# A change to a kernel

A Trainium2 kernel in raw Bass. Each change is traced through the code before it is run; then its result is given, and at the end why.

## The inputs

From the reference program:

~~~python
D_MODEL = 1024
BATCH = 1
SEQ = 1024
DEPTH = 2
DEC_BATCH = 1
DEC_SEQ = 32
PAST_LEN = 1024
CHUNK = 64
QBLOCK = 128
D_MIX = D_MODEL
M_HEADS = 8
M_DK = 64
M_DV = 64
M_WIDTH = M_HEADS * M_DV
A_HEADS = 8
NOPE_DIM = 64
ROPE_DIM = 32
V_DIM = 64
A_WIDTH = A_HEADS * V_DIM
Q_RANK = 256
KV_RANK = 256
ROPE_THETA = 10000.0
D_FF = -(-8 * D_MODEL // (3 * 256)) * 256
RMS_EPS = 1e-6
F_BIAS_INIT = 3.0
ATTN_SCALE = (NOPE_DIM + ROPE_DIM) ** -0.5
IN_SIZES = (M_HEADS * M_DK, M_HEADS * M_DK, M_WIDTH, M_WIDTH, 2 * M_HEADS, Q_RANK, KV_RANK, ROPE_DIM)
D_IN = 2 * M_HEADS * M_DK + 2 * M_WIDTH + 2 * M_HEADS + Q_RANK + KV_RANK + ROPE_DIM
kernel_name = "hymba_mlstm_mla_streaming_step"
_drawn_inputs = setup_inputs
def setup_inputs(seed: int = 0) -> dict:
    key = jax.random.key(seed)
    ks = jax.random.split(key, 24)
    f32 = jnp.float32
    def nrm(k, shape, scale):
        return jax.random.normal(k, shape, f32) * scale
    def gain(k, shape):
        return 1.0 + 0.05 * jax.random.normal(k, shape, f32)
    b_gates = jnp.concatenate([nrm(ks[8], (DEPTH, M_HEADS), 0.1),
                               F_BIAS_INIT + nrm(ks[9], (DEPTH, M_HEADS), 0.5)], axis=-1)
    return {
        "x_prompt": nrm(ks[0], (BATCH, SEQ, D_MODEL), 1.0),
        "x_sample": nrm(ks[1], (DEC_BATCH, DEC_SEQ, D_MODEL), 1.0),
        "cache_ckv": nrm(ks[2], (DEPTH, DEC_BATCH, PAST_LEN, KV_RANK), 1.0),
        "cache_krope": nrm(ks[3], (DEPTH, DEC_BATCH, PAST_LEN, ROPE_DIM), 1.0),
        "state_mlstm_C": nrm(ks[4], (DEPTH, DEC_BATCH, M_HEADS, M_DK, M_DV), 0.5),
        "state_mlstm_n": nrm(ks[5], (DEPTH, DEC_BATCH, M_HEADS, M_DK), 0.5),
        "state_mlstm_m": nrm(ks[6], (DEPTH, DEC_BATCH, M_HEADS), 1.0),
        "g_pre_mix": gain(ks[10], (DEPTH, D_MODEL)),
        "g_post_mix": gain(ks[11], (DEPTH, D_MODEL)),
        "g_pre_ffn": gain(ks[12], (DEPTH, D_MODEL)),
        "g_post_ffn": gain(ks[13], (DEPTH, D_MODEL)),
        "w_in": nrm(ks[7], (DEPTH, D_MODEL, D_IN), D_MODEL ** -0.5),
        "b_gates": b_gates,
        "g_mlstm_head": gain(ks[14], (DEPTH, M_WIDTH)),
        "g_q_norm": gain(ks[15], (DEPTH, Q_RANK)),
        "w_uq": nrm(ks[16], (DEPTH, Q_RANK, A_HEADS * (NOPE_DIM + ROPE_DIM)), Q_RANK ** -0.5),
        "g_kv_norm": gain(ks[17], (DEPTH, KV_RANK)),
        "w_ukv": nrm(ks[18], (DEPTH, KV_RANK, A_HEADS * (NOPE_DIM + V_DIM)), KV_RANK ** -0.5),
        "w_out": nrm(ks[19], (DEPTH, D_MIX, D_MODEL), D_MIX ** -0.5),
        "w_ffn_in": nrm(ks[20], (DEPTH, D_MODEL, 2 * D_FF), D_MODEL ** -0.5),
        "w_ffn_out": nrm(ks[21], (DEPTH, D_FF, D_MODEL), D_FF ** -0.5),
    }
def setup_inputs(seed=0):
    import zlib
    import numpy as np
    out = dict(_drawn_inputs(seed))
    spreads = {}
    factors = {'g_q_norm': 4.183}
    for name, (base, spread) in spreads.items():
        noise = np.random.default_rng([zlib.crc32(name.encode()), seed]).standard_normal(out[name].shape)
        drawn = base * np.exp(spread * noise) if base else spread * noise
        out[name] = jnp.asarray(drawn.astype(out[name].dtype))
    for name, factor in factors.items():
        out[name] = (out[name] * factor).astype(out[name].dtype)
    return out
~~~

## The kernel

This version passes the check below. Parts that the changes do not touch are left out, as marked.

~~~python
from contextlib import ExitStack
import concourse.bass as bass
from concourse import mybir
F32 = mybir.dt.float32
F32R = mybir.dt.float32r
ALU = mybir.AluOpType
ACT = mybir.ActivationFunctionType
AX = mybir.AxisListType.X
P = 128
D = 1024
KT = D // P
SEQ, DEC, PAST = 1024, 32, 1024
T = SEQ + DEC
# ... lines 14 to 16 left out
HEADS, HD = 8, 64
PAIRS = HEADS // 2
# ... lines 19 to 24 left out
TP = CH * P
CG = 3
KEYS = T + PAST
HB = HD + 1
# ... lines 29 to 31 left out
SCALE = float(96) ** -0.5
NEG = -1e30
COL_Q, COL_K, COL_V, COL_O, COL_G = 0, 512, 1024, 1536, 2048
# ... lines 35 to 53 stand in the diff
MAX_BLOCKS = [(_i, _k, min(_k + BANK, (_i + 1) * P)) for _i in range(SEQ // P) for _k in range(0, (_i + 1) * P, BANK)]
NM = len(MAX_BLOCKS)
def encoder_step(nc, a, o):
    with ExitStack() as ctx:
# ... lines 58 to 61 left out
        def home(name, col, cols, dt=F32, rows=P):
            return nc.alloc_sbuf_tensor_at(name, [rows, cols], dt, offset=base + 4 * col)
# ... lines 64 to 68 left out
        def sem(name):
            return ctx.enter_context(nc.semaphore(name))
        X = sb("residual", KT * T)
        Y = sb("branch", KT * T)
        STAGE = place[0]
        HH, HL = sb("act_hi", KT * T, F32R), sb("act_lo", KT * T, F32R)
# ... lines 75 to 83 left out
        UROW = sb("b_minus_m", TP, rows=8)
        TRIG = home("trig", UCOL, T)[64:128, :]
        IDN = sb("identity", P)
# ... lines 87 to 100 left out
        PS = ctx.enter_context(nc.psum_tensor("acc", [P, 8 * BANK], F32))
        x_spill = nc.dram_tensor("x_spill", [P, KT * T], F32, kind="Internal").ap()
        def bank(b, w, rows=(0, P), off=0):
            return PS[rows[0]:rows[1], b * BANK + off:b * BANK + off + w]
        def pset(s, rows=(0, P)):
            return PS[rows[0]:rows[1], 3 * s * BANK:3 * (s + 1) * BANK].rearrange("p (n c) -> p n c", n=3)[:, :, 0:TG]
        def by(ap, n):
            return ap.rearrange("p (n c) -> p n c", n=n)
# ... lines 109 to 114 left out
        def yt(k):
            return Y[:, k * T:(k + 1) * T]
        QT, KTT, VT, OM = X[:, 0:TP], X[:, TP:2 * TP], X[:, 2 * TP:3 * TP], X[:, 3 * TP:3 * TP + T]
# ... lines 118 to 121 left out
        def cs(c, rows=(0, P), cols=(0, 2 * HB)):
# ... lines 123 to 126 left out
        QTS = (QT, Y[:, 4 * T:4 * T + TP])
        KTS = (KTT, Y[:, 4 * T + TP:4 * T + 2 * TP])
# ... lines 129 to 136 left out
        CQH, CQL = home("cq_hi", STAGE, 2 * T, F32R), home("cq_lo", STAGE + 2 * T, 2 * T, F32R)
        CKH, CKL = home("ckv_hi", STAGE + 4 * T, 2 * T, F32R), home("ckv_lo", STAGE + 6 * T, 2 * T, F32R)
        HEAD0, HEAD1 = STAGE + 8 * T, STAGE + 8 * T + 4 * SEQ
        QH = [home(f"q_hi{i}", c, SEQ, F32R) for i, c in enumerate((HEAD0, HEAD1))]
        QL = [home(f"q_lo{i}", c + SEQ, SEQ, F32R) for i, c in enumerate((HEAD0, HEAD1))]
        KH = [home(f"k_hi{i}", c + 2 * SEQ, SEQ, F32R) for i, c in enumerate((HEAD0, HEAD1))]
        KL = [home(f"k_lo{i}", c + 3 * SEQ, SEQ, F32R) for i, c in enumerate((HEAD0, HEAD1))]
        NAT, QA = home("latent_rows", HEAD1, CH * 288), home("sample_absorbed", HEAD1 + CH * 288, 512)
        OCH, OCL = home("sample_latent_hi", HEAD1 + CH * 288, 512, F32R), home("sample_latent_lo", HEAD1 + CH * 288 + 512, 512, F32R)
        CKN = home("cache_krope_rows", HEAD1 + 4 * SEQ, 256)
# ... lines 147 to 154 stand in the diff
        KRF = Y[64:96, 6 * T:6 * T + KEYS]
        KRRAW = 7 * T
        VN = X[:, 0:8 * 768]
# ... lines 158 to 166 left out
        slab_free = [sem(f"slab_free{i}") for i in range(3)]
        tile_done = sem("tile_done")
        emptied = [sem("set_emptied0"), sem("set_emptied1")]
        x_ready, x_spilled, x_back = sem("x_ready"), sem("x_spilled"), sem("x_back")
        in_turned, in_taken = sem("in_turned"), sem("in_taken")
# ... lines 172 to 178 stand in the diff
        mixer_cleared = sem("mixer_cleared")
        state_loaded, state_stored, states_ready = sem("state_loaded"), sem("state_stored"), sem("states_ready")
        chain_done, vx_tail, kv_turned, vx_ready, kw_ready, upd_ready = sem("chain_done"), sem("vx_tail"), sem("kv_turned"), sem("vx_ready"), sem("kw_ready"), sem("upd_ready")
        u_split, u_ready, pt_ready = sem("u_split"), sem("u_ready"), sem("pt_ready")
# ... lines 183 to 185 left out
        cache_loaded, rows_known = sem("cache_loaded"), sem("rows_known")
# ... lines 187 to 213 left out
        def _(sp):
# ... lines 215 to 219 left out
            def slab(l, slot, use, source):
                sp.wait_ge(raw_free[slot], l * RAW_USES[slot] + use + 1)
# ... lines 222 to 224 left out
                sp.dma_start(dst, source).then_inc(raw_landed[slot], 16)
            for l in range(LAYERS):
                one = bass.ds(l, 1)
                sp.wait_ge(raw_free[0], l * RAW_USES[0] + 1)
                g = RAW[:, 0:SLAB].rearrange("p (k c) -> p k c", k=KT)
                for dst, src, n in ((0, COL_G, 8), (32, COL_G + 8, 8), (64, COL_KR, 32), (96, COL_KR + 16, 16), (112, COL_KR, 16)):
                    sp.dma_start(g[:, :, dst:dst + n], w_in[one, :, :, src:src + n].rearrange("l p k c -> (l p) k c")).then_inc(gate_raw_landed, 16)
                def pair_slab(p, i):
                    col = (COL_Q, COL_K, COL_V, COL_O)[i]
                    slab(l, i % 2, RAW_PAIRS[i % 2] + 2 * p + i // 2, w_in[one, :, :, bass.ds(p * P + col, P)])
                def latent_slab(i):
                    slab(l, i % 2, RAW_LATENT[i % 2] + i // 2, w_in[one, :, :, COL_CQ + i * P:COL_CQ + (i + 1) * P])
                def store_states(p):
                    for cn, nn, c in (("C_prompt", "n_prompt", 8), ("C_sample", "n_sample", 9)):
                        for h in range(2):
                            r, j = (64 * h, 64 * h + 64), HB * h
                            sp.dma_start(o[cn][one, 0, bass.ds(2 * p + h, 1), :, :].rearrange("l h d e -> (l h d) e"), cs(c, r, (j, j + HD)))\
# ... lines 242 to 248 stand in the diff
                        pair_slab(p + 1, i)
                    sp.wait_ge(chain_done, l * PAIRS + p + 1)
                    pair_slab(p + 1, 3)
# ... lines 252 to 254 left out
                sp.wait_ge(chain_done, (l + 1) * PAIRS)
                latent_slab(3)
                store_states(PAIRS - 1)
                for k in range(2):
                    sp.wait_ge(raw_free[k], l * RAW_USES[k] + RAW_UQ[k] + 1)
                    hs = RAW[:, k * SLAB:(k + 1) * SLAB].rearrange("p (h c) -> p h c", h=HEADS)
                    for dst, src, n in ((0, 0, 96), (96, 80, 16), (112, 64, 16)):
                        sp.dma_start(hs[:, :, dst:dst + n], w_uq[one, :, k, :, src:src + n].rearrange("l p h c -> (l p) h c")).then_inc(uq_landed[k], 16)
# ... lines 263 to 287 left out
        def _(pool):
# ... lines 289 to 291 left out
            def split(l, slot, use, landed, count, to=None, to_use=None):
                to, to_use = (slot, use) if to is None else (to, to_use)
                pool.wait_ge(landed, count)
                pool.wait_ge(slab_free[to], l * SPLIT_USES[to] + to_use + 1)
                raw = RAW[:, slot * SLAB:(slot + 1) * SLAB]
                hi, lo = slab_parts(to, 0, SLAB)
                pool.tensor_tensor(hi, raw, ONES[:, 0:1].broadcast_to([P, SLAB]), ALU.mult)
                pool.drain()
                pool.tensor_tensor(lo, raw, hi, ALU.subtract).then_inc(slab_ready[to], 1)
# ... lines 301 to 318 stand in the diff
                pool.wait_ge(csq_added, l * 2 + 1)
                pool.tensor_tensor(W2[64:128, T:2 * T], Y[64:128, KRRAW:KRRAW + T], TRIG, ALU.mult).then_inc(kr_mul, 1)
                pool.drain()
                wide = lambda t: t.rearrange("p (s h c) -> p s h c", s=2, h=HEADS)
                for k in range(2):
                    pool.wait_ge(raw_landed[k], (l * RAW_PLAIN + RAW_UKV[k] - (2 - k) + 1) * 16)
                    for e in range(2):
                        raw = RAW[:, k * SLAB:(k + 1) * SLAB].rearrange("p (h s c) -> p s h c", s=2, h=HEADS)[:, e]
                        hi, lo = wide(WKH[:, k * SLAB:(k + 1) * SLAB])[:, e], wide(WKL[:, k * SLAB:(k + 1) * SLAB])[:, e]
                        pool.tensor_tensor(hi, raw, ONES[:, 0:1].unsqueeze(2).broadcast_to([P, HEADS, HD]), ALU.mult)
# ... lines 329 to 348 left out
                def lo_parts(h):
                    hd = l * HEADS + h
                    pool.wait_ge(qhi_ready, hd + 1)
                    pool.tensor_tensor(QL[h % 2][0:96], QF, QH[h % 2][0:96], ALU.subtract).then_inc(q_split, 1)
                    pool.drain()
                    pool.wait_ge(khi_ready, hd + 1)
                    pool.tensor_tensor(KL[h % 2][0:64], KF[h % 2], KH[h % 2][0:64], ALU.subtract).then_inc(k_split, 1)
# ... lines 356 to 371 left out
                with pool.Fori(0, KT // 2) as m:
                    for i in range(2):
# ... lines 374 to 380 stand in the diff
                        to, use = FFN_STEPS[i]
                        plain_split(l, slot, (u1 if slot else u0 + 1) + 3 * g + i // 2, 2 - slot, to, use + 2 * g)
                for i, (to, use) in enumerate(FFN_LAST):
                    slot = (i + 1) % 2
                    plain_split(l, slot, (u1 if slot else u0 + 1) + 3 * (FG - 1) + i // 2, 2 - slot, to, use)
        @block.tensor
        def _(pe):
# ... lines 388 to 391 left out
            def wait_slab(l, slot, use):
                pe.wait_ge(slab_ready[slot], l * SPLIT_USES[slot] + use + 1)
            def wait_set(l, s, use):
                pe.wait_ge(emptied[s], l * SET_USES[s] + use + 1)
            def product_step(l, slot, slot_use, s, set_use, k, frees=()):
                frees = list(frees)
                if k == 0:
                    wait_slab(l, slot, slot_use)
                    wait_set(l, s, set_use)
                wh, wl = slab_parts(slot, k * P, (k + 1) * P)
                for n in range(NG):
                    x = slice(k * T + n * TG, k * T + (n + 1) * TG)
                    out = bank(3 * s + n, TG)
                    mm = pe.matmul(out, wh, HH[:, x], start=k == 0, stop=False)
                    if k == 0 and frees:
                        mm.then_inc(slab_free[frees.pop(0)], 1)
                    pe.matmul(out, wl, HH[:, x], start=False, stop=False)
                    mm = pe.matmul(out, wh, HL[:, x], start=False, stop=k == KT - 1)
                return mm
            def product(l, slot, slot_use, s, set_use, frees=(), ready=None):
                for k in range(KT):
                    if ready is not None:
# ... lines 414 to 426 stand in the diff
                    mm = pe.matmul(bank(n, TG), ONES[:, :], total[:, n * TG:(n + 1) * TG], start=True, stop=True)
                mm.then_inc(ms_ready, 1)
# ... lines 429 to 436 left out
            for c in range(CH):
# ... lines 438 to 441 left out
                for k in range(KT):
                    src = Y[:, c * D + k * P:c * D + (k + 1) * P] if c < CH - 1 else W2[0:DEC, k * P:(k + 1) * P]
                    mm = pe.transpose(bank(2 * (c % 4), w, off=k * P), src, IDN[0:w, 0:w])
                mm.then_inc(in_turned, 1)
# ... lines 446 to 454 stand in the diff
                        mm = product_step(l, i % 2, SLAB_PAIRS[i % 2] + 2 * p + i // 2, 0, SET_PAIRS + 4 * p + i, k,
                                          frees=(1 - i % 2,) if i else ())
                        if k == KT - 1:
                            mm.then_inc(tile_done, 1)
                def mlstm(p, par):
                    u = l * PAIRS + p
                    pe.wait_ge(mout_done, u * 3 + 1)
                    wait_set(l, 0, SET_PAIRS + 4 * p + 3)
# ... lines 463 to 467 left out
                    pe.transpose(bank(7, P, off=P), KTS[par][:, last], IDN[:, :]).then_inc(kv_turned, 1)
                    for c in range(CH - 1):
                        mm = pe.transpose(PS[:, 5 * BANK + c * P:5 * BANK + (c + 1) * P], KTS[par][:, c * P:(c + 1) * P], IDN[:, :])
                    mm.then_inc(kv_turned, 1)
                    fill(p + 1, 0, 3)
# ... lines 473 to 477 left out
                    mm.then_inc(upd_ready, 1)
                    fill(p + 1, 3, 6)
# ... lines 480 to 488 stand in the diff
                    pe.wait_ge(states_ready, u + 1)
                    u_rows(0)
                    for g in range(3):
# ... lines 492 to 517 left out
                        fill(p + 1, f + 4, f + 8)
                        pe.wait_ge(hn_ready, n + 1)
                        for c in range(CG):
                            mm = pe.transpose(bank(6, P, off=c * P), HBUF[:, c * P:(c + 1) * P], IDN[:, :])
# ... lines 522 to 535 stand in the diff
                mlstm(1, 1)
                mlstm(2, 0)
                mlstm(PAIRS - 1, 1)
                pe.wait_ge(mout_done, l * PAIRS * 3 + PAIRS * 3 + 1)
                mean_square(l, 1, csq_added, l * 2 + 1)
                pe.wait_ge(cache_loaded, (l + 1) * 32)
                for kt in range(2):
                    for t in range(8):
                        mm = pe.transpose(PS[:, 3 * BANK + (kt * 8 + t) * P:3 * BANK + (kt * 8 + t + 1) * P],
                                          CN[:, t * 256 + kt * P:t * 256 + (kt + 1) * P], IDN[:, :])
# ... lines 546 to 563 left out
                def q_head(h):
# ... lines 565 to 569 left out
                    if h == HEADS - 1:
                        pe.drain().then_inc(slab_free[0], 1)
                        pe.drain().then_inc(slab_free[1], 1)
# ... lines 573 to 585 left out
                def turn_max(h, b):
                    pe.wait_ge(max_ready, l * HEADS + h + 1)
                    pe.transpose(bank(b, P, (0, 16)), MAXT[:, :], IDN[:, :]).then_inc(m_turned, 1)
                pe.wait_ge(kr_full, l + 1)
                pe.wait_ge(lat_ready, l * 4 + 2)
                wait_slab(l, 0, SLAB_UQ[0])
                wait_slab(l, 1, SLAB_UQ[1])
# ... lines 593 to 600 left out
                for c in range(CH):
# ... lines 602 to 607 left out
                    pe.transpose(bank(b, ROPE, (0, w), 2 * P), KRF[:, c * P:c * P + w], IDN[64:96, 64:96]).then_inc(nat_turned, 1)
# ... lines 609 to 661 left out
                for k in range(2):
                    for t in range(9):
                        w = P if t < 8 else DEC
                        rows = CN[:, t * 256 + k * P:t * 256 + (k + 1) * P] if t < 8 else NAT[0:DEC, 8 * 288 + k * P:8 * 288 + (k + 1) * P]
# ... lines 666 to 727 left out
                with pe.Fori(0, KT // 2) as m:
                    product(l, 0, SLAB_OUT[0] + m, 0, SET_OUT[0] + m, ready=lambda k: pe.wait_ge(mix_ready, l * KT + k + 1)).then_inc(tile_done, 1)
                    product(l, 1, SLAB_OUT[1] + m, 1, SET_OUT[1] + m, frees=(0,)).then_inc(tile_done, 1)
                    pe.drain().then_inc(slab_free[1], 1)
                mean_square(l, 3, sq_added, l * SUMS + SUMS_OF[2])
                sum_squares(l, 2)
                def inner(step, s, set_use, frees, ready=None):
                    slot, use = step
                    product(l, slot, use, s, set_use, frees, ready).then_inc(tile_done, 1)
                def outer(g, slots, s0, set_uses, frees):
                    for slot, use in slots:
                        wait_slab(l, slot, use)
                    pe.wait_ge(ff_ready, (l * FG + g + 1) * 2)
                    for m in range(KT):
                        s = (s0 + m) % 2
                        wait_set(l, s, set_uses[s] + m // 2)
                        for j in range(2):
                            wh, wl = slab_parts(slots[j][0], m * P, (m + 1) * P)
                            for n in range(NG):
# ... lines 747 to 749 left out
                                if m == j == n == 0:
                                    mm.then_inc(slab_free[frees], 1)
                                pe.matmul(out, wl, RH[:, x], start=False, stop=False)
                                mm = pe.matmul(out, wh, RL[:, x], start=False, stop=j == 1)
                        mm.then_inc(tile_done, 1)
# ... lines 755 to 771 stand in the diff
                mean_square(l, 5, sq_added, l * SUMS + SUMS_OF[4])
            pe.wait_ge(x_ready, (LAYERS + 1) * KT)
            for c in range(CH):
# ... lines 775 to 777 left out
                for k in range(KT):
                    mm = pe.transpose(bank(2 * (c % 4), P, (0, w), k * P), X[:, k * T + c * P:k * T + c * P + w], IDN[:, :])
                mm.then_inc(out_turned, 1)
        @block.scalar
        def _(act):
            def square(l, i, k, src):
                act.activation(W2[:, (k % 2) * T:(k % 2 + 1) * T], src, ACT.Square).then_inc(sq_ready, 1)
            def squares_of_x(l, i, ready):
                for k in range(KT):
                    act.wait_ge(ready, l * KT + k + 1)
# ... lines 788 to 790 left out
            def rstd(l, i, width, out=RS):
# ... lines 792 to 794 left out
                act.activation(out[:, 0:T], out[:, 0:T], ACT.Exp, scale=-0.5).then_inc(rs_ready, 1)
            def hi_of_h(l, i):
                for k in range(KT):
                    act.wait_ge(scaled, l * 2 * KT + i * KT + k + 1)
                    act.activation(HH[:, k * T:(k + 1) * T], yt(k), ACT.Copy).then_inc(hi_ready, 1)
            act.dma_start(IDN[:, :], a["identity"]).then_inc(const_loaded, 16)
# ... lines 801 to 830 left out
            with act.Fori(0, LAYERS) as l:
                one = bass.ds(l, 1)
# ... lines 833 to 840 stand in the diff
                    for i in range(a // KT, b // KT):
                        act.wait_ge(tile_done, l * TILES + TILE_PAIRS + 4 * p + i + 1)
                        if isinstance(p, int) and p == PAIRS:
                            dst, func, scale = X[:, i * T:(i + 1) * T], ACT.Copy, 1.0
                        else:
                            dst, func, scale = ((QTS[par], ACT.Copy, 1.0), (KTS[par], ACT.Copy, HD ** -0.5), (VT, ACT.Copy, 1.0),
                                                (OMS[par], ACT.Sigmoid, 1.0))[i]
                        act.activation(by(dst[:, 0:T], 3), pset(0), func, scale=scale).then_inc(emptied[0], 1)
                act.wait_ge(f_ready, l + 1)
                act.activation(gt(3, 0, T), gt(2, 0, T), ACT.Exp)
# ... lines 851 to 857 stand in the diff
                act.activation(X[32:40, G4:G4 + TP], gt(4), ACT.Exp).then_inc(gate_exps, 1)
                act.activation(X[64:72, G4:G4 + TP], gt(2), ACT.Exp, scale=-1.0).then_inc(gate_exps, 1)
                act.activation(X[96:104, G4:G4 + TP], gt(0), ACT.Copy).then_inc(gate_exps, 1)
                with nc.allow_non_contiguous_dma("last m of each head"):
                    act.dma_start(o["m_prompt"][one, 0, :].rearrange("l h -> h l"), SMALL[0:8, 7:8], allow_slow_non_contiguous=True).then_inc(m_stored, 16)
                    act.dma_start(o["m_sample"][one, 0, :].rearrange("l h -> h l"), SMALL[0:8, 8:9], allow_slow_non_contiguous=True).then_inc(m_stored, 16)
                def mlstm(p, par):
                    u = l * PAIRS + p
# ... lines 866 to 869 left out
                    act.activation(vx[:, CH - 1:CH], bank(7, P).rearrange("p (c h e) -> p c h e", c=1, h=2), ACT.Copy).then_inc(vx_tail, 1)
                    act.activation(vx[:, 0:CH - 1], PS[:, 3 * BANK:5 * BANK].rearrange("p (c h e) -> p c h e", c=CH - 1, h=2), ACT.Copy).then_inc(vx_ready, 1)
# ... lines 872 to 889 left out
                    for g in range(3):
                        n = u * 3 + g
                        f = 6 + 8 * g
                        fill(p + 1, 1 - par, f, f + 4)
# ... lines 894 to 896 left out
                        act.activation(SMALL[:, 48:54], SMALL[:, 48:54], ACT.Ln, bias=CONST[:, 0:1], scale=1.0 / HD)
                        act.drain()
# ... lines 899 to 905 stand in the diff
                mlstm(PAIRS - 1, 1)
                act.wait_ge(mout_done, (l + 1) * PAIRS * 3 + 1)
                act.dma_start(CKN[:, :].rearrange("p (t c) -> p t c", t=8),
                              a["cache_krope"][one, 0, :, :].rearrange("l (t p) c -> p (l t) c", p=P)).then_inc(cache_loaded, 16)
# ... lines 910 to 916 left out
                act.activation(CT.rearrange("p (k c) -> p k c", k=2)[:, :, DEC:T], by(PS[:, 3 * BANK:7 * BANK], 2), ACT.Copy).then_inc(cache_taken, 1)
                for i in range(2):
                    if i == 1:
                        rstd(l, 2, RANK, LRS[1])
                    for j in range(2):
                        act.wait_ge(lat_scaled, l * 4 + 2 * i + j + 1)
                        act.activation((CQH, CKH)[i][:, j * T:(j + 1) * T], X[:, (2 * i + j) * T:(2 * i + j + 1) * T], ACT.Copy).then_inc(lat_hi, 1)
                act.wait_ge(wuk_turned, l + 1)
                act.activation(WUKT, PS[0:64, 3 * BANK:7 * BANK], ACT.Copy).then_inc(wuk_taken, 1)
                act.wait_ge(state_stored, (l + 1) * PAIRS * 128 + 16)
                def q_nope_part(h):
# ... lines 928 to 931 left out
                    act.activation(QF[0:64], PS[0:64, 0:SEQ], ACT.Copy).then_inc(q_nope, 1)
                def q_hi_part(h):
                    act.drain()
                    act.wait_ge(qf_ready, l * HEADS + h + 1)
                    act.activation(QH[h % 2][0:96], QF, ACT.Copy).then_inc(qhi_ready, 1)
                def k_hi_part(h):
                    act.wait_ge(kf_ready, l * HEADS + h + 1)
                    act.activation(KH[h % 2][0:64], KF[h % 2], ACT.Copy).then_inc(khi_ready, 1)
                q_nope_part(0)
                act.wait_ge(sq_proj, l + 1)
                act.activation(QS[0:64, :], bank(2, 256, (0, 64)), ACT.Copy).then_inc(sq_nope, 1)
                act.wait_ge(kr_full, l + 1)
                act.activation(KH[0][64:96], KRF[:, 0:SEQ], ACT.Copy).then_inc(krope_hi, 1)
                for c in range(CH):
                    w = P if c < CH - 1 else DEC
                    act.wait_ge(nat_turned, l * CH + c + 1)
                    act.activation(NAT[0:w, c * 288:(c + 1) * 288], bank(3 + c % 4, 288, (0, w)), ACT.Copy).then_inc(nat_staged, 1)
                q_hi_part(0)
                act.wait_ge(nat_staged, (l + 1) * CH)
                rows = NAT[:, 0:(CH - 1) * 288].rearrange("p (c e) -> p c e", c=CH - 1)
                last = (CH - 1) * 288
                act.dma_start(o["new_ckv_prompt"][one, 0, :, :].rearrange("l (c t) e -> t (l c) e", t=P), rows[:, :, 0:RANK]).then_inc(nat_stored, 16)
                act.dma_start(o["new_krope_prompt"][one, 0, :, :].rearrange("l (c t) e -> t (l c) e", t=P), rows[:, :, RANK:288]).then_inc(nat_stored, 16)
                act.dma_start(o["new_ckv_sample"][one, 0, :, :].rearrange("l t c -> (l t) c"), NAT[0:DEC, last:last + RANK]).then_inc(nat_stored, 16)
                act.dma_start(o["new_krope_sample"][one, 0, :, :].rearrange("l t c -> (l t) c"), NAT[0:DEC, last + RANK:last + 288]).then_inc(nat_stored, 16)
# ... lines 957 to 959 left out
                for kt in range(0, 8, 2):
# ... lines 961 to 963 left out
                    act.activation(v4[:, kt, :, 128:192], src[:, :, 1], ACT.Copy).then_inc(v_even, 1)
# ... lines 965 to 971 left out
                act.activation(PT9[0:DEC, P:2 * P], bank(2, P, (0, DEC)), ACT.Copy).then_inc(pt_second, 1)
                act.wait_ge(ss_mixed, l + 1)
                act.activation(OCH[:, :], bank(7, 512), ACT.Copy).then_inc(oc_hi, 1)
# ... lines 975 to 981 left out
                for h in range(HEADS):
                    hd, n = l * HEADS + h, h + 1
                    for b in range(NB):
# ... lines 985 to 988 left out
                        act.activation(PR[b % 4][:, 0:q1 - q0], bank(3 + b % 3, q1 - q0), ACT.Exp, scale=SCALE).then_inc(p_exp, 1)
# ... lines 990 to 993 left out
                        if n == 1 and b == 3:
                            act.wait_ge(attn_out, l + 1)
                            act.wait_ge(nat_stored, (l + 1) * 64)
                            act.activation(KH[1][64:96], KRF[:, 0:SEQ], ACT.Copy).then_inc(krope_hi, 1)
# ... lines 998 to 1007 left out
                for k in range(KT):
                    act.activation(HH[:, k * T:(k + 1) * T], yt(k), ACT.Copy).then_inc(mix_hi, 1)
                with act.Fori(0, KT // 2) as m:
                    for i in range(2):
                        act.wait_ge(emptied[i], l * SET_USES[i] + SET_OUT[i] + m + 2)
# ... lines 1013 to 1018 left out
                act.wait_ge(tile_done, l * TILES + TILE_FFN + 1)
                act.activation(by(W2[:, 0:T], 3), pset(0), ACT.Silu).then_inc(emptied[0], 1)
                with act.Fori(0, FG - 1) as g:
                    base = l * TILES + TILE_FFN + 12 * g
                    act.wait_ge(tile_done, base + 3)
                    act.wait_ge(ff_ready, (l * FG + g) * 2 + 1)
                    act.activation(by(W2[:, T:2 * T], 3), pset(0), ACT.Silu).then_inc(emptied[0], 1)
                    act.wait_ge(tile_done, base + 5)
                    act.activation(by(W2[:, 0:T], 3), pset(0), ACT.Silu).then_inc(emptied[0], 1)
                act.wait_ge(tile_done, l * TILES + TILE_FFN + 12 * (FG - 1) + 3)
                act.wait_ge(ff_ready, (l * FG + FG - 1) * 2 + 1)
                act.activation(by(W2[:, T:2 * T], 3), pset(0), ACT.Silu).then_inc(emptied[0], 1)
                act.preload_act_table_set("natural_log_exp_and_others")
                for m in range(KT):
                    s = m % 2
                    act.wait_ge(emptied[s], (l + 1) * SET_USES[s] + 1 - (KT // 2 - 1 - m // 2))
# ... lines 1035 to 1045 left out
            act.wait_ge(state_stored, 16 + 128 * PAIRS * LAYERS)
            act.wait_ge(nat_stored, 64 * LAYERS)
        @block.vector
        def _(dve):
            def add_square(l, i, k, n):
                dve.drain()
                dve.wait_ge(sq_ready, (l * 4 + i) * KT + k + 1)
                dve.tensor_tensor(SS[:, :], SS[:, :], W2[:, n * T:(n + 1) * T], ALU.add).then_inc(sq_added, 1)
            def normed(l, i, norm):
# ... lines 1055 to 1063 stand in the diff
                       .then_inc(scaled, 1)
                    if k >= 1:
                        lo(k - 1)
                lo(KT - 1)
            def residual(l, norm, gain, signal):
                dve.wait_ge(rs_ready, l * NORMS + norm + 1)
                for k in range(KT):
                    dve.scalar_tensor_tensor(out=yt(k), in0=yt(k), scalar=GN[:, bass.ds((l * 4 + gain) * KT + k, 1)], in1=RS[:, :],
                                             op0=ALU.mult, op1=ALU.mult)
                    dve.drain()
                    dve.tensor_tensor(xt(k), xt(k), yt(k), ALU.add).then_inc(signal, 1)
            for s in range(2):
                dve.memset(SH[:, s * SLAB:(s + 1) * SLAB].bitcast(F32), 0.0).then_inc(slab_free[s], 1)
                dve.memset(RS[:, 32 + 8 * s:40 + 8 * s], 0.0).then_inc(emptied[s], 1)
            dve.memset(RH[:, 2 * T:2 * T + SLAB].bitcast(F32), 0.0).then_inc(slab_free[2], 1)
# ... lines 1079 to 1099 left out
            with dve.Fori(0, LAYERS) as l:
# ... lines 1101 to 1104 left out
                dve.wait_ge(tile_done, l * TILES + 1)
# ... lines 1106 to 1108 left out
                dve.tensor_copy(g3(1), pset(0, (32, 40))).then_inc(emptied[0], 1)
# ... lines 1110 to 1132 left out
                dve.tensor_tensor(gt(0), gt(0), gt(3), ALU.subtract)
                dve.drain()
                dve.tensor_copy(SMALL[0:8, 21:28], SMALL[0:8, 0:7])
                dve.tensor_tensor(SMALL[0:8, 10:19], SMALL[0:8, 10:19], SMALL[0:8, 0:9], ALU.subtract)
                dve.drain()
                dve.tensor_tensor(SMALL[0:8, 30:39], SMALL[0:8, 10:19], SMALL[0:8, 20:29], ALU.add)
                c9 = lambda ap: ap.rearrange("p (c t) -> p c t", c=CH)
                over = lambda ap: ap.unsqueeze(2).broadcast_to([8, CH, P])
                dve.tensor_tensor(c9(gt(1)), c9(UROW[:, :]), over(SMALL[0:8, 20:29]), ALU.add)
# ... lines 1142 to 1152 stand in the diff
                dve.tensor_copy(DEC_ALL[:, :], bank(6, PAIRS * CH))
                dve.drain()
                dve.memset(SMALL[0:8, 60:61], 0.0).then_inc(gates_ready, 1)
                for t in (*QTS, *KTS, VT):
                    dve.memset(t[:, T:TP], 0.0)
# ... lines 1158 to 1162 left out
                def mlstm(p, par):
# ... lines 1164 to 1173 left out
                    dve.tensor_tensor(kw[:, CH - 1:CH], bank(7, P, off=P).rearrange("p (c h e) -> p c h e", c=1, h=2),
                                      per_token(1, CH - 1, CH, HD), ALU.mult).then_inc(kw_ready, 1)
                    dve.wait_ge(upd_ready, u + 1)
                    dve.wait_ge(state_stored, u * 128 + 16)
                    dve.tensor_tensor(X[:, C0 + 2 * HB:C0 + 10 * 2 * HB].rearrange("p (g c e) -> p g c e", g=3, c=3),
                                      PS[:, 3 * BANK:6 * BANK].rearrange("p (g r) -> p g r", g=3)[:, :, 0:6 * HB].rearrange("p g (c e) -> p g c e", c=3),
                                      BM[:, :].unsqueeze(1).unsqueeze(1).broadcast_to([P, 3, 3, 2 * HB]), ALU.mult).then_inc(states_ready, 1)
# ... lines 1181 to 1190 left out
                    for g in range(3):
# ... lines 1192 to 1216 left out
                        dve.tensor_reduce(SMALL[:, 48:54], SQ.rearrange("p (c e) -> p c e", c=6), AX, ALU.add).then_inc(ms_head, 1)
# ... lines 1218 to 1289 left out
                dve.tensor_tensor(QS[64:96, :], W2[64:96, T:T + 256], W2[96:128, T:T + 256], ALU.add).then_inc(sq_rope, 1)
# ... lines 1291 to 1319 left out
                dve.tensor_tensor(OCL[:, :], bank(7, 512), OCH[:, :], ALU.subtract).then_inc(oc_lo, 1)
# ... lines 1321 to 1347 left out
                for k in range(KT):
                    dve.wait_ge(mix_hi, l * KT + k + 1)
                    dve.tensor_tensor(HL[:, k * T:(k + 1) * T], yt(k), HH[:, k * T:(k + 1) * T], ALU.subtract).then_inc(mix_ready, 1)
                dve.memset(SS[:, :], 0.0)
                dve.drain()
                with dve.Fori(0, KT // 2) as m:
                    for i in range(2):
                        dve.wait_ge(tile_done, l * TILES + TILE_OUT + 2 * m + i + 1)
                        dve.tensor_copy(by(Y[:, bass.ds((2 * m + i) * T, T)], 3), pset(i)).then_inc(emptied[i], 1)
                        add_square(l, 1, 2 * m + i, i)
                dve.wait_ge(x_back, (l + 1) * 16)
                residual(l, 3, 1, mid_ready)
# ... lines 1360 to 1366 stand in the diff
                    w, f = slice(j * T, (j + 1) * T), slice(j * T, (j + 1) * T)
                    dve.wait_ge(tile_done, tile + 1)
                    dve.wait_ge(emptied[0], gate_emptied)
                    dve.tensor_tensor(by(W2[:, w], 3), pset(1), by(W2[:, w], 3), ALU.mult).then_inc(emptied[1], 1)
                    dve.drain()
                    dve.tensor_copy(RH[:, f], W2[:, w])
                    dve.drain()
                    dve.tensor_tensor(RL[:, f], W2[:, w], RH[:, f], ALU.subtract).then_inc(ff_ready, 1)
                def outer(tile, s0, last=False):
                    for m in range(KT):
                        s = (s0 + m) % 2
                        dve.wait_ge(tile_done, tile + m + 1)
                        dve.tensor_tensor(by(yt(m), 3), pset(s), by(yt(m), 3), ALU.add).then_inc(emptied[s], 1)
# ... lines 1380 to 1448 left out
~~~

## The check

Each version is built for the chip and then run in the instruction-level simulator with its race detector on. The run must end, and the outputs must be finite and agree with the reference within bounds. A version can fail by a data race, a semaphore race, a deadlock, NaN or inf, wrong values, a read of memory that it has not written, or a refusal by the build. The simulator fills memory that was never written with NaN and refuses most reads of bytes that still belong to an earlier tile.

## Change 1, to the kernel above

~~~diff
--- before.py
+++ after.py
@@ -35,19 +35,18 @@
 COL_CQ, COL_CKV, COL_KR = 2064, 2320, 2576
 RAW_PAIRS, RAW_LATENT, RAW_UQ, RAW_UKV, RAW_OUT, RAW_FFN = (1, 0), (9, 8), (11, 10), (12, 11), (13, 12), (17, 16)
 RAW_USES, RAW_PLAIN = (50, 49), 48
-SLAB_PAIRS, SLAB_LATENT, SLAB_UQ, SLAB_OUT, SLAB_FFN = (1, 0), (9, 8), (11, 10), (12, 11), (16, 15)
-SPLIT_USES = (38, 37, 22)
-FFN_STEPS = ((1, 15), (2, 0), (0, 17), (1, 16), (2, 1), (0, 18))
-FFN_LAST = ((1, 35), (2, 20), (0, 37), (1, 36), (2, 21))
-SET_PAIRS, SET_OUT, SET_FFN = 1, (21, 0), (25, 4)
-SET_USES = (91, 70)
+SLAB_PAIRS, SLAB_LATENT, SLAB_UQ, SLAB_OUT, SLAB_FFN = (0, 0), (8, 8), (10, 10), (11, 11), (15, 15)
+SPLIT_USES = (37, 37, 23)
+FFN_STEPS = ((1, 15), (2, 1), (0, 16), (1, 16), (2, 2), (0, 17))
+FFN_LAST = ((1, 35), (2, 21), (0, 36), (1, 36), (2, 22))
+SET_PAIRS, SET_OUT, SET_FFN = 0, (20, 1), (24, 5)
+SET_USES = (90, 71)
 TILES = 161
 TILE_PAIRS, TILE_LATENT, TILE_OUT, TILE_FFN = 1, 17, 21, 29
 NORMS = 6
 SUMS = 2 * (KT - 1) + 2 * KT
 SUMS_OF = (0, KT - 1, 2 * KT - 1, 3 * KT - 2, SUMS)
-LO_POOL = (1, 3, 5)
-LO_DVE = (0, 2, 4, 6, 7)
+FIRST_PAIR = ((1, 1, 0), (0, 2, 0), (2, 0, 1), (3, 1, 1))
 KROWS, MROWS = 112, 104
 BLOCKS = [(_kt, _kt * P, 512) for _kt in range(4)] + [(_kt, max(512, _kt * P), SEQ) for _kt in range(8)]
 NB, NHALF = len(BLOCKS), 4
@@ -147,8 +146,8 @@
         W0 = STAGE + 16 * T
         WKH, WKL = home("w_ukv_hi", W0, 2 * SLAB, F32R), home("w_ukv_lo", W0 + 2 * SLAB, 2 * SLAB, F32R)
         CN = home("cache_ckv_rows", W0 + 4 * SLAB, 2048)
-        UHI, ULO = home("u_hi", W0, TP, F32R, 8), home("u_lo", W0 + TP, TP, F32R, 8)
-        IDR, CMR = home("identity_r", W0 + 2 * TP, P, F32R), home("causal_r", W0 + 2 * TP + P, P, F32R)
+        UHL, SPREAD = home("u_hi_lo", W0, TP, F32R, 40), home("spread", W0 + TP, 8, F32R, 40)
+        IDR, CMR = home("identity_r", W0 + TP + 8, P, F32R), home("causal_r", W0 + TP + 8 + P, P, F32R)
         CT = Y[:, 4 * T:6 * T]
         PTT = Y[:, 4 * T:4 * T + 2048]
         QS, PT9 = home("sample_q", N4COL, 256), home("sample_p_new", N4COL, 256)
@@ -172,7 +171,7 @@
         sq_ready, sq_added = sem("sq_ready"), sem("sq_added")
         csq_ready, csq_added = sem("csq_ready"), sem("csq_added")
         ms_ready, rs_ready = sem("ms_ready"), sem("rs_ready")
-        scaled, hi_ready, h_ready, h_ready_pool = sem("scaled"), sem("hi_ready"), sem("h_ready"), sem("h_ready_pool")
+        scaled, hi_ready, h_ready = sem("scaled"), sem("hi_ready"), sem("h_ready")
         f_ready, softplus_ready, args_ready = sem("f_ready"), sem("softplus_ready"), sem("args_ready")
         gate_exps, gate_turned, gates_ready = sem("gate_exps"), sem("gate_turned"), sem("gates_ready")
         m_stored = sem("m_stored")
@@ -242,7 +241,7 @@
                               .then_inc(state_stored, 16)
                             sp.dma_start(o[nn][one, 0, bass.ds(2 * p + h, 1), :].rearrange("l h d -> (l h d)").unsqueeze(1), cs(c, r, (j + HD, j + HB)))\
                               .then_inc(state_stored, 16)
-                for i in range(4):
+                for i, _, _ in FIRST_PAIR:
                     pair_slab(0, i)
                 for p in range(PAIRS - 1):
                     for i in range(3):
@@ -301,18 +300,15 @@
                 pool.drain().then_inc(raw_free[slot], 1)
             def plain_split(l, slot, use, skipped=0, to=None, to_use=None):
                 split(l, slot, use, raw_landed[slot], (l * RAW_PLAIN + use - skipped + 1) * 16, to, to_use)
-            def before_norm(l, i):
-                for k in LO_POOL:
-                    pool.wait_ge(hi_ready, (l * 2 + i) * KT + k + 1)
-                    pool.tensor_tensor(HL[:, k * T:(k + 1) * T], yt(k), HH[:, k * T:(k + 1) * T], ALU.subtract).then_inc(h_ready_pool, 1)
             with pool.Fori(0, LAYERS) as l:
                 split(l, 0, 0, gate_raw_landed, (l + 1) * 16 * 5)
-                before_norm(l, 0)
-                with pool.Fori(0, PAIRS) as p:
+                for i, to, use in FIRST_PAIR:
+                    plain_split(l, i % 2, RAW_PAIRS[i % 2] + i // 2, 1 - i % 2, to, use)
+                with pool.Fori(0, PAIRS - 1) as p:
                     for i in range(4):
-                        plain_split(l, i % 2, RAW_PAIRS[i % 2] + 2 * p + i // 2, 1 - i % 2)
+                        plain_split(l, i % 2, RAW_PAIRS[i % 2] + 2 + 2 * p + i // 2, 1 - i % 2, i % 2, SLAB_PAIRS[i % 2] + 2 + 2 * p + i // 2)
                 for i in range(4):
-                    plain_split(l, i % 2, RAW_LATENT[i % 2] + i // 2, 1 - i % 2)
+                    plain_split(l, i % 2, RAW_LATENT[i % 2] + i // 2, 1 - i % 2, i % 2, SLAB_LATENT[i % 2] + i // 2)
                 for k in range(2):
                     split(l, k, RAW_UQ[k], uq_landed[k], (l + 1) * 48, k, SLAB_UQ[k])
                 pool.wait_ge(tile_done, l * TILES + TILE_OUT)
@@ -374,7 +370,6 @@
                         plain_split(l, i, RAW_OUT[i] + m, 2 - i, i, SLAB_OUT[i] + m)
                 u0, u1 = RAW_FFN
                 plain_split(l, 0, u0, 2, 0, SLAB_FFN[0])
-                before_norm(l, 1)
                 with pool.Fori(0, FG - 1) as g:
                     for i in range(6):
                         slot = (i + 1) % 2
@@ -414,13 +409,8 @@
                         ready(k)
                     mm = product_step(l, slot, slot_use, s, set_use, k, frees)
                 return mm
-            def h_tile(l, i):
-                def wait(k):
-                    if k in LO_POOL:
-                        pe.wait_ge(h_ready_pool, (l * 2 + i) * len(LO_POOL) + LO_POOL.index(k) + 1)
-                    else:
-                        pe.wait_ge(h_ready, (l * 2 + i) * len(LO_DVE) + LO_DVE.index(k) + 1)
-                return wait
+            def wait_tile(l, i, k):
+                pe.wait_ge(h_ready, (l * 2 + i) * KT + k + 1)
             def mean_square(l, i, summed, count, total=SS):
                 pe.wait_ge(summed, count)
                 for n in range(NG):
@@ -446,9 +436,16 @@
             pe.wait_ge(in_taken, CH)
             with pe.Fori(0, LAYERS) as l:
                 sum_squares(l, 0)
-                mm = product(l, 0, 0, 0, 0, ready=h_tile(l, 0))
-                mm.then_inc(tile_done, 1)
+                for k in range(KT):
+                    wait_tile(l, 0, k)
+                    gate = product_step(l, 0, 0, 0, 0, k)
+                    keys = product_step(l, 1, 0, 1, 0, k)
+                gate.then_inc(tile_done, 1)
+                keys.then_inc(tile_done, 1)
                 pe.drain().then_inc(slab_free[0], 1)
+                pe.drain().then_inc(slab_free[1], 1)
+                def first_pair(i, slot, slot_use, set_use, frees):
+                    product(l, slot, slot_use, 0, set_use, frees).then_inc(tile_done, 1)
                 def fill(p, a, b):
                     for t in range(a, b):
                         i, k = t // KT, t % KT
@@ -480,9 +477,7 @@
                     def u_rows(g):
                         t = slice(g * 3 * P, (g + 1) * 3 * P)
                         for h in range(2):
-                            row = IDR[0:8, 2 * p + h:2 * p + h + 1].broadcast_to([8, P])
-                            pe.matmul(bank(3 + h, 3 * P), row, UHI[:, t], start=True, stop=False)
-                            pe.matmul(bank(3 + h, 3 * P), row, ULO[:, t], start=False, stop=False)
+                            pe.matmul(bank(3 + h, 3 * P), SPREAD[:, 2 * p + h:2 * p + h + 1].broadcast_to([40, P]), UHL[:, t], start=True, stop=False)
                             mm = pe.matmul(by(bank(3 + h, 3 * P), 3), IDR[:, :], CMR[:, :].unsqueeze(1).broadcast_to([P, 3, P]), start=False, stop=True)
                         mm.then_inc(u_ready, 1)
                     pe.wait_ge(u_split, l + 1)
@@ -522,14 +517,16 @@
                         mm.then_inc(ht_ready, 1)
                     fill(p + 1, 30, 32)
                     pe.drain().then_inc(slab_free[1], 1)
-                fill(0, 0, 2 * KT)
+                first_pair(0, 2, 0, 1, ())
                 pe.wait_ge(gate_exps, l * 4 + 4)
+                wait_set(l, 1, 1)
                 for c in range(CH):
                     mm = pe.transpose(PS[:, 3 * BANK + c * P:3 * BANK + (c + 1) * P], X[:, G4 + c * P:G4 + (c + 1) * P], IDN[:, :])
                 for j in range(PAIRS):
                     mm = pe.matmul(bank(6, CH, off=j * CH), SEL[:, j * P:(j + 1) * P], SMALL[0:8, 40:40 + CH], start=True, stop=True)
                 mm.then_inc(gate_turned, 1)
-                fill(0, 2 * KT, 4 * KT)
+                first_pair(2, 0, 1, 2, (2,))
+                first_pair(3, 1, 1, 3, (0,))
                 pe.drain().then_inc(slab_free[1], 1)
                 pe.wait_ge(gates_ready, l + 1)
                 mlstm(0, 0)
@@ -755,17 +752,21 @@
                     for slot, _ in slots:
                         pe.drain().then_inc(slab_free[slot], 1)
                 s0, s1 = SET_FFN
-                inner((0, SLAB_FFN[0]), 0, s0, (), h_tile(l, 1))
+                for k in range(KT):
+                    wait_tile(l, 1, k)
+                    gate = product_step(l, 0, SLAB_FFN[0], 0, s0, k)
+                    up = product_step(l, 1, SLAB_FFN[1], 1, s1, k)
+                gate.then_inc(tile_done, 1)
+                up.then_inc(tile_done, 1)
                 pe.drain().then_inc(slab_free[0], 1)
                 with pe.Fori(0, FG - 1) as g:
                     step = [(slot, use + 2 * g) for slot, use in FFN_STEPS]
-                    inner(step[0], 1, s1 + 6 * g, ())
                     inner(step[1], 0, s0 + 1 + 6 * g, (1,))
                     inner(step[2], 1, s1 + 1 + 6 * g, (2,))
                     inner(step[3], 0, s0 + 2 + 6 * g, (0,))
                     outer(g, step[4:6], 1, (s0 + 3 + 6 * g, s1 + 2 + 6 * g), 1)
+                    inner((FFN_STEPS[0][0], FFN_STEPS[0][1] + 2 * g + 2), 1, s1 + 6 + 6 * g, ())
                 n6 = 6 * (FG - 1)
-                inner(FFN_LAST[0], 1, s1 + n6, ())
                 inner(FFN_LAST[1], 0, s0 + 1 + n6, (1,))
                 inner(FFN_LAST[2], 1, s1 + 1 + n6, (2,))
                 outer(FG - 1, FFN_LAST[3:5], 0, (s0 + 2 + n6, s1 + 2 + n6), 0)
@@ -833,8 +834,6 @@
                 act.preload_act_table_set("natural_log_exp_and_others")
                 squares_of_x(l, 0, x_ready)
                 act.dma_start(x_spill, X[:, :]).then_inc(x_spilled, 16)
-                act.dma_start(CN[:, :].rearrange("p (t c) -> p t c", t=8),
-                              a["cache_ckv"][one, 0, :, :].rearrange("l (t p) c -> p (l t) c", p=P)).then_inc(cache_loaded, 16)
                 rstd(l, 0, D)
                 hi_of_h(l, 0)
                 def fill(p, par, a, b):
@@ -851,7 +850,10 @@
                 act.drain()
                 act.activation(gt(3, 0, T), gt(3, 0, T), ACT.Ln, bias=CONST[0:8, 1:2]).then_inc(softplus_ready, 1)
                 act.wait_ge(x_spilled, (l + 1) * 16)
-                fill(0, 0, 0, KT)
+                act.wait_ge(tile_done, l * TILES + 2)
+                act.activation(by(KTT[:, 0:T], 3), pset(1), ACT.Copy, scale=HD ** -0.5).then_inc(emptied[1], 1)
+                act.wait_ge(tile_done, l * TILES + 3)
+                act.activation(by(QT[:, 0:T], 3), pset(0), ACT.Copy).then_inc(emptied[0], 1)
                 act.wait_ge(args_ready, l + 1)
                 act.activation(SMALL[0:8, 40:40 + CH], SMALL[0:8, 30:30 + CH], ACT.Exp)
                 act.activation(X[0:8, G4:G4 + TP], gt(1), ACT.Exp).then_inc(gate_exps, 1)
@@ -899,7 +901,9 @@
                         act.activation(SMALL[:, 48:54], SMALL[:, 48:54], ACT.Exp, scale=-0.5).then_inc(rr_ready, 1)
                         fill(p + 1, 1 - par, f + 4, f + 8)
                     fill(p + 1, 1 - par, 30, 32)
-                fill(0, 0, KT, 4 * KT)
+                fill(0, 0, 2 * KT, 4 * KT)
+                act.dma_start(CN[:, :].rearrange("p (t c) -> p t c", t=8),
+                              a["cache_ckv"][one, 0, :, :].rearrange("l (t p) c -> p (l t) c", p=P)).then_inc(cache_loaded, 16)
                 mlstm(0, 0)
                 mlstm(1, 1)
                 mlstm(2, 0)
@@ -1055,9 +1059,8 @@
                 dve.wait_ge(rs_ready, l * NORMS + norm + 1)
                 gain = 0 if i == 0 else 2
                 def lo(k):
-                    if k in LO_DVE:
-                        dve.wait_ge(hi_ready, l * 2 * KT + i * KT + k + 1)
-                        dve.tensor_tensor(HL[:, k * T:(k + 1) * T], yt(k), HH[:, k * T:(k + 1) * T], ALU.subtract).then_inc(h_ready, 1)
+                    dve.wait_ge(hi_ready, l * 2 * KT + i * KT + k + 1)
+                    dve.tensor_tensor(HL[:, k * T:(k + 1) * T], yt(k), HH[:, k * T:(k + 1) * T], ALU.subtract).then_inc(h_ready, 1)
                 for k in range(KT):
                     dve.scalar_tensor_tensor(out=yt(k), in0=xt(k),
                                              scalar=GN[:, bass.ds((l * 4 + gain) * KT + k, 1)], in1=RS[:, :], op0=ALU.mult, op1=ALU.mult)\
@@ -1142,11 +1145,14 @@
                 dve.tensor_tensor(c9(gt(4)), c9(gt(0)), over(SMALL[0:8, 10:19]), ALU.add)
                 dve.drain()
                 dve.memset(SMALL[0:8, 60:61], 0.0).then_inc(args_ready, 1)
-                dve.tensor_copy(UHI[:, :], UROW[:, :])
+                dve.memset(UHL[:, :].bitcast(F32), 0.0)
+                dve.drain()
+                dve.tensor_copy(UHL[0:8, :], UROW[:, :])
                 dve.tensor_copy(IDR[:, :], IDN[:, :])
+                dve.tensor_tensor(SPREAD[:, :], IDN[0:40, 0:8], IDN[0:40, 32:40], ALU.add)
                 dve.tensor_copy(CMR[:, :], CM[:, :])
                 dve.drain()
-                dve.tensor_tensor(ULO[:, :], UROW[:, :], UHI[:, :], ALU.subtract).then_inc(u_split, 1)
+                dve.tensor_tensor(UHL[32:40, :], UROW[:, :], UHL[0:8, :], ALU.subtract).then_inc(u_split, 1)
                 dve.wait_ge(gate_turned, l + 1)
                 dve.tensor_copy(N4[:, :].rearrange("p (c q h) -> p c q h", c=CH, q=4),
                                 PS[:, 3 * BANK:3 * BANK + TP].rearrange("p (c q h) -> p c q h", c=CH, q=4)[:, :, :, 0:8])
@@ -1360,7 +1366,6 @@
                 dve.drain()
                 normed(l, 1, 4)
                 dve.drain()
-                dve.wait_ge(h_ready_pool, (l + 1) * 2 * len(LO_POOL))
                 dve.memset(Y[:, :], 0.0)
                 dve.memset(SS[:, :], 0.0)
                 def inner(g, j, tile, gate_emptied):
~~~

### Trace

1. Hunks in order.
- Constants: slab, set and split bases; `FIRST_PAIR` replaces `LO_POOL`/`LO_DVE`.
- `UHL` (40 rows) and `SPREAD` replace `UHI`/`ULO`; `IDR`, `CMR` move.
- `h_ready_pool` goes.
- SP loads pair 0 in the order 1, 0, 2, 3.
- Pool: `before_norm` goes; pair 0 is split into slots 1, 2, 0, 1.
- PE: `wait_tile`; gate and keys interleave in sets 0 and 1; `first_pair`; one `u_rows` matmul of K=40; a new `wait_set(l, 1, 1)`; FFN gate and up interleave, with later ups moved to the loop's end.
- ACT: the CN load moves later; keys leave from `pset(1)`, then Q.
- DVE: `lo` covers all k; it builds `UHL`/`SPREAD`; the wait before `memset(Y)` goes.

2. Raw slots. Slot 0 takes gate 0, i=0 use 1, i=2 use 2. Slot 1 takes i=1 use 0, i=3 use 1. SP's `pair_slab` uses `RAW_PAIRS[i % 2] + 2 * p + i // 2`, which agrees with Pool's use, and both queues take 1, 0, 2, 3. For i=1 Pool waits `raw_landed[1]` at (48l+1)·16; for i=0, use 1 with one skipped gives the same count on slot 0. The counts match.

3. Slab slots.
- Slot 0: gate 0, V 1, pair p≥1 at 2p and 2p+1 up to 7, latent 8–9, UQ 10, OUT 11–14, FFN from 15. FFN steps are 16+2g and 17+2g, the last 36, so 37 uses.
- Slot 1: keys 0, O 1, then 2–9, 10, 11–14, and 15 to 36: 37 uses.
- Slot 2: Q 0, then 1+2g, 2+2g up to 20 for g=9 (FG = 11), and 21, 22: 23 uses.

Pool's loop, `SLAB_PAIRS[i % 2] + 2 + 2 * p + i // 2`, gives 2 and 3 at p=0, and PE's `fill(1)` asks for 2 and 3. All three totals equal `SPLIT_USES`.

4. Is every use freed once? Gate and keys are freed by the two drains, Q by the first matmul of `first_pair(2, 0, 1, 2, (2,))`, V by `first_pair(3, 1, 1, 3, (0,))`, O by the following `pe.drain().then_inc(slab_free[1], 1)`. The Trainium skill's TensorE page has matmuls complete in program order, so an increment on V's first matmul follows Q's last read. Frees and uses balance.

5. PSUM sets. Set 0 has gate 0, Q 1, V 2, O 3, pair p at 4p+i, latent 16–19, OUT 20–23, FFN from 24. Set 1 has keys 0, OUT 1–4, FFN from 5. Totals move 91→90 and 70→71. `wait_set(l, 0, SET_PAIRS + 4 * p + 3)` at p=0 needs initial + gate + Q + V = 4, so V is emptied; at p=1 it needs 8, which again ends with V. Gate transposes into banks 3–5 wait `emptied[1]` ≥ 71l+2, met by ACT's keys copy. OUT's ACT wait for i=1, m=0 is 71l+3: initial, keys, first OUT. These agree.

6. Does tile order still match? Gate 1, keys 2, Q 3, V 4, O 5. ACT waits 2 for `pset(1)`, 3 for Q, and `fill` waits 1+2+1=4 and 5. For the FFN: gate 1, up 2, then gate 12g+3, up 12g+4, gate 12g+5, outer 12g+6 to 12g+13, next up 12g+14, which is up of g+1. At g=9 the moved call uses slot 1 use 15+18+2=35 and set s1+60, exactly the removed `FFN_LAST[0]` with n6=60. ACT's waits +3 and +5 hold.

7. Can the new start deadlock? PE needs gate (slot 0) and keys (slot 1), both split before Pool waits on anything new. Pool's Q split waits `slab_free[2]` ≥ 23l+1, given by the initial memset or earlier frees. Pool's V split waits the drain after gate and keys. ACT takes keys and Q before `args_ready`; Q on PE needs only gate emptied, done by DVE from `tile_done` 1. PE's `gate_exps` wait comes after Q. No cycle is visible.

8. Which bytes does slot 2 share? The initial clear `RH[:, 2 * T:2 * T + SLAB]` puts its high part in RH from column 2112. The allocation of RH and RL is left out; W0 = STAGE+16T is the column after `HH` and `HL`, so RH then RL there is plausible. Under that layout slot 2 is W0+2112..3136 and W0+5248..6272. The new small tiles end at W0 + 1152+8+256 = 1416, below 2112, whereas the former ones reached 2560. CN spans 4096..6144, over the low part; its DMA now follows `fill(0, 0, 2 * KT, 4 * KT)`, which waits tiles 4 and 5, after Q's reads at tile 3. `cache_loaded` still gains 32 per layer before PE's wait.

9. Could Pool now reach slot 2 in the FFN too early, since use 1 was freed in the mixer and `before_norm(l, 1)` no longer holds it? Pool first does slot 0 use 15 and slot 1 use 15, whose frees require OUT's last products to have run, behind PE's attention reads of WKL and CN. PE order covers that. WKL itself is written after `tile_done` ≥ `TILE_OUT`, past Q.

10. Without Pool's reads of Y, is `memset(Y)` safe? `lo(k)` waits `hi_ready` for each k, so ACT's reads are finished, and `dve.drain()` precedes the memset. `h_ready` now gains 8 per norm and PE waits (2l+i)·8+k+1. First trip 1, last trip of layer 1, i=1: 32. Good.

11. New operands. `SPREAD` row r, column c is IDN[r,c]+IDN[r,32+c]: one at r=c and r=c+32, zero elsewhere. Its inputs share start partition 0. `UHL` rows 8–31 are zeroed, drained, then rows 0–7 are written, drained, then rows 32–39. The product is high + low of head 2p+h, as the two former matmuls gave. The last write raises `u_split` behind a drain that covers `SPREAD`, `IDR` and `CMR`. K=40 fits the array and 384 columns fit a bank.

12. Could the build object to `UHL[:, :].bitcast(F32)` cleared as F32 and read as F32R? The slab clears use the same bitcast, though there a split overwrites them before any matmul. Here rows 8–31 reach PE unrewritten. The Trainium skill does not say; zero is numerically harmless, and this residue stays open.

13. Does keys' earlier copy into X collide? ACT waits `x_spilled` first, and tile 2 needs every `h_ready`, so DVE's reads of `xt(k)` are over. ACT writes `gt(3)` before that spill wait, which suggests the gate rows lie outside X; their definition is left out. `KTT[:, 0:T]` is disjoint from the tail memset.

14. No fault stands. The riskiest new access is slot 2 sharing bytes with CN and the gate tiles; the moved CN load after tile 5 and the packed layout ending at 1416 close it under the inferred placement. The F32-cleared `UHL` rows are the smaller doubt. A pass is the forecast.

Verdict before the run: it passes the check (chance of passing: 80 in 100).

### Result

The version passed the check. It also gave the right result on a Trainium2 chip.

## Why change 1 passed

A near version failed with a data race:

~~~text
PsumBankConflict: PSUM bank conflict (core 0): PE WRITE(acc) and the earlier PE WRITE(acc) both use PSUM bank 3, partitions 0-31, and nothing orders them: the earlier instruction is PE instruction #551 and engine PE is only synchronized with PE instructions through #523. PSUM collision: two Tensor Engine matmuls from different row tiles (stationary operands at SBUF partitions 0 and 32, tiling mode 32x128) write the same PSUM bank quadrant (partitions 0-127 and 0-127) without ordering. The PE array runs different row tiles of one tiling mode concurrently; on trn2 this is NRT error 1004 (PSUM_COLLISION) at 4 or more fp32 columns per matmul and silently wrong sums at 1-2 columns.
[cut]
~~~

From that version to this one:

~~~diff
--- before.py
+++ after.py
@@ -147,6 +147,6 @@
         WKH, WKL = home("w_ukv_hi", W0, 2 * SLAB, F32R), home("w_ukv_lo", W0 + 2 * SLAB, 2 * SLAB, F32R)
         CN = home("cache_ckv_rows", W0 + 4 * SLAB, 2048)
-        UHI, ULO = home("u_hi", W0, TP, F32R)[0:8, :], home("u_lo", W0, TP, F32R)[32:40, :]
-        IDR, CMR = home("identity_r", W0 + TP, P, F32R), home("causal_r", W0 + TP + P, P, F32R)
+        UHL, SPREAD = home("u_hi_lo", W0, TP, F32R, 40), home("spread", W0 + TP, 8, F32R, 40)
+        IDR, CMR = home("identity_r", W0 + TP + 8, P, F32R), home("causal_r", W0 + TP + 8 + P, P, F32R)
         CT = Y[:, 4 * T:6 * T]
         PTT = Y[:, 4 * T:4 * T + 2048]
@@ -478,7 +478,5 @@
                         t = slice(g * 3 * P, (g + 1) * 3 * P)
                         for h in range(2):
-                            rows = [IDR[r:r + 8, r + 2 * p + h:r + 2 * p + h + 1].broadcast_to([8, P]) for r in (0, 32)]
-                            pe.matmul(bank(3 + h, 3 * P), rows[0], UHI[:, t], start=True, stop=False)
-                            pe.matmul(bank(3 + h, 3 * P), rows[1], ULO[:, t], start=False, stop=False)
+                            pe.matmul(bank(3 + h, 3 * P), SPREAD[:, 2 * p + h:2 * p + h + 1].broadcast_to([40, P]), UHL[:, t], start=True, stop=False)
                             mm = pe.matmul(by(bank(3 + h, 3 * P), 3), IDR[:, :], CMR[:, :].unsqueeze(1).broadcast_to([P, 3, P]), start=False, stop=True)
                         mm.then_inc(u_ready, 1)
@@ -1148,9 +1146,12 @@
                 dve.drain()
                 dve.memset(SMALL[0:8, 60:61], 0.0).then_inc(args_ready, 1)
-                dve.tensor_copy(UHI[:, :], UROW[:, :])
+                dve.memset(UHL[:, :].bitcast(F32), 0.0)
+                dve.drain()
+                dve.tensor_copy(UHL[0:8, :], UROW[:, :])
                 dve.tensor_copy(IDR[:, :], IDN[:, :])
+                dve.tensor_tensor(SPREAD[:, :], IDN[0:40, 0:8], IDN[0:40, 32:40], ALU.add)
                 dve.tensor_copy(CMR[:, :], CM[:, :])
                 dve.drain()
-                dve.tensor_tensor(ULO[:, :], UROW[:, :], UHI[:, :], ALU.subtract).then_inc(u_split, 1)
+                dve.tensor_tensor(UHL[32:40, :], UROW[:, :], UHL[0:8, :], ALU.subtract).then_inc(u_split, 1)
                 dve.wait_ge(gate_turned, l + 1)
                 dve.tensor_copy(N4[:, :].rearrange("p (c q h) -> p c q h", c=CH, q=4),
~~~

The easiest place to break was the high and low parts of the row in `u_rows`. This version puts both in one operand, `UHL` of 40 rows, and multiplies it once by `SPREAD[:, 2 * p + h:2 * p + h + 1].broadcast_to([40, P])`. That matmul and the following `IDR[:, :]` matmul both have stationary operands starting at partition 0, so no second row tile writes the bank.

The near version kept two matmuls, with `rows` taken `for r in (0, 32)`: `UHI` on rows 0-7 and `ULO` on rows 32-39, both into `bank(3 + h, 3 * P)`. Its message names stationary operands at partitions 0 and 32, both writing bank 3, unordered. The message does not name the lines, but this pair writes bank 3 at h=0, and its two matmuls are the only ones that the diff to the passing version removes.

The deciding rule stands in the message and in the Trainium skill's PSUM page: different row tiles may not write one PSUM bank at the same time, and software must order them. Queue order on TensorE does not do that. In the kernel before the change, `UHI` and `ULO` both sat on rows 0-7, hence in one row tile.

Joining the parts adds rows 8-31 to the contraction. `dve.memset(UHL[:, :].bitcast(F32), 0.0)` and the drain after it make them zero. `SPREAD` is also zero there, but zero times NaN would not be. The near version on a chip: not run.

The trace in hindsight. The outcome was reached without the deciding point. Step 11 came nearest: it showed the sum of the two parts, the zeroed rows and the drains. It closed the matmul with "K=40 fits the array" and did not ask about row tiles. Step 14 ranked slot 2 as the riskiest access instead.

Step 7 is false in "Q on PE needs only gate emptied": `product_step` also runs `wait_slab(l, slot, slot_use)`, here slot 2 use 0, though the step covers that split earlier.

Step 8 rests on a guessed placement of `RH` and `RL`, and step 13 on the unseen `gt`. The pass shows no fault from either in this run. It also settles step 12's doubt: the build accepted the `UHL` rows cleared through `bitcast(F32)`.

To carry over. When matmuls that add into one PSUM bank are merged or given operands on other partitions, compare the start partitions of their stationary operands: unordered writes from different row tiles of one tiling mode to the same bank quadrant collide, and a joined operand needs its gap rows zeroed.
